# A change to a kernel

A Trainium2 kernel in Tile for eight cores. Each change is traced through the code before it is run; then its result is given, and at the end why.

## The inputs

From the reference program:

~~~python
D_MODEL = 1024
BATCH = 1
SEQ = 1024
DEPTH = 1
PLE_DIM = 256
D_CONF = D_MODEL // 2
D_SC = D_MODEL // 2
N_GROUPS_CONF = 8
N_GROUPS_SC = 8
CONF_KERNEL = 31
SC_KERNEL = 3
FFN_KERNEL = 3
D_FF = 2816
EPS = 1e-6
W_IN_COLS = 2 * D_CONF + 3 * D_SC + 2 * D_MODEL
GRID_W = 64
CTX_LEN = 256
D_MIX = D_MODEL
D_ATTN = D_MIX // 2
D_POOL = D_MIX - D_ATTN
MLA_HEADS = 4
QK_NOPE_DIM = 128
QK_ROPE_DIM = 64
QK_HEAD_DIM = QK_NOPE_DIM + QK_ROPE_DIM
V_HEAD_DIM = D_ATTN // MLA_HEADS
Q_LORA_RANK = 256
KV_LORA_RANK = 128
ROPE_AXIS_DIM = QK_ROPE_DIM // 2
ROPE_BASE = 10000.0
POOL_WINDOWS = (2, 4, 8, 16)
POOL_GROUPS = len(POOL_WINDOWS)
POOL_GROUP_DIM = D_POOL // POOL_GROUPS
Q_BLOCK = 128
NORM_EPS = 1e-6
OFF_CQ = 0
OFF_CKV = OFF_CQ + Q_LORA_RANK
OFF_KR = OFF_CKV + KV_LORA_RANK
OFF_GA = OFF_KR + QK_ROPE_DIM
OFF_PIN = OFF_GA + D_ATTN
OFF_GP = OFF_PIN + D_POOL
D_IN_PROJ = OFF_GP + D_POOL
_drawn_inputs = setup_float32
def setup_float32(seed=0):
    out = dict(first_inputs(seed))
    for name, value in second_inputs(seed + 1).items():
        if name != "x":
            out[name + "_2"] = value
    return out
def setup_float32(seed=0):
    import zlib
    import numpy as np
    out = dict(_drawn_inputs(seed))
    spreads = {}
    factors = {'b_gate': 8.0,
     'conv_a_b': 4.79,
     'ln_a_g': 3.21,
     'ln_a_b': 8.0,
     'conv_f_b': 6.214,
     'g_ple': 7.987,
     'ctx_2': 8.0,
     'c_ctx_2': 8.0,
     'b_mod_2': 5.488,
     'norm_g_2': 3.107,
     'q_lora_g_2': 8.0,
     'w_uq_2': 4.478,
     'kv_lora_g_2': 8.0,
     'q_norm_g_2': 8.0,
     'k_norm_g_2': 8.0,
     'pool_scale_2': 4.412}
    for name, (base, spread) in spreads.items():
        noise = np.random.default_rng([zlib.crc32(name.encode()), seed]).standard_normal(out[name].shape)
        drawn = base * np.exp(spread * noise) if base else spread * noise
        out[name] = __import__('jax').numpy.asarray(drawn.astype(out[name].dtype))
    for name, factor in factors.items():
        out[name] = (out[name] * factor).astype(out[name].dtype)
    return out
def setup_inputs():
    return {k: jnp.asarray(v).astype(jnp.bfloat16) for k, v in setup_float32(0).items()}
~~~

## The kernel

This version passes the check below. Parts that the changes do not touch are left out, as marked.

~~~python
import numpy as np
from concourse import mybir, bass
BF = mybir.dt.bfloat16
FP = mybir.dt.float32
HF = mybir.dt.float16
I32 = mybir.dt.int32
ACT = mybir.ActivationFunctionType
OP = mybir.AluOpType
AX = mybir.AxisListType
EPS = 1e-6
ALL8 = ("core_a", "core_b", "hbm")
GROUPS = [list(range(8))]
# ... lines 13 to 22 left out
def _tables():
    t = np.zeros((8, 128, 1 + 512 + 512), np.float32)
    pos = np.arange(1024)
    inv = 10000.0 ** (-np.arange(16, dtype=np.float32) / 16)
    ar = (pos // 64)[:, None].astype(np.float32) * inv
    ac = (pos % 64)[:, None].astype(np.float32) * inv
    ang = np.concatenate([ar, ar, ac, ac], -1)
    cos, sin = np.cos(ang), np.sin(ang)
    d = np.arange(128) % 64
    for c in range(8):
        t[c, :, 0] = 0.0 if c == 0 else 1.0
        rows = 128 * c + np.arange(128)
        j = np.arange(128)
        qr = (j % 8) * 128 + 16 * c + j // 8
        t[c, :, 1:129] = cos[rows][:, d].T
        t[c, :, 129:257] = sin[rows][:, d].T
        t[c, :, 257:385] = cos[qr][:, d].T
        t[c, :, 385:513] = sin[qr][:, d].T
        for g, w in enumerate((2, 4, 8, 16)):
            lo = np.clip(rows - w // 2, 0, 1024)
            hi = np.clip(rows - w // 2 + w, 0, 1024)
            t[c, :, 513 + 128 * g : 641 + 128 * g] = 1.0 / (hi - lo)
    return t
def _rot():
    m = np.zeros((128, 128), np.float16)
    for b in (0, 64):
        for h in (0, 32):
            for i in range(16):
                m[b + h + 16 + i, b + h + i] = -1.0
                m[b + h + i, b + h + 16 + i] = 1.0
    return m
def kernel(tc, ins, outs):
    nc = tc.nc
    pid = nc.partition_id()
# ... lines 57 to 67 stand in the diff
        return ap.unsqueeze(2).to_broadcast([ap.shape[0], ap.shape[1], n])
    def midb(ap, k):
        return ap.unsqueeze(1).to_broadcast([ap.shape[0], k, ap.shape[1]])
    def kview(ap, cols):
        return ap.rearrange("(k p) n -> p k n", p=128)[:, :, cols]
    def preload(name):
        S.preload_act_table_set(name)
    TANH, LNEXP, GELU = "exp_and_others", "natural_log_exp_and_others", "gelu_apprx_tanh_and_others"
    preload(TANH)
    pvs_ = {}
    for t in "ABCD":
        pvs_[t] = st([128, 128], BF, "pv" + t)
        V.memset(pvs_[t][:], 0.0)
    ones = st([128, 128], BF, "ones")
    V.memset(ones[:], 1.0)
    ident = st([128, 128], BF, "ident")
    ident16 = st([128, 128], HF, "ident16")
    G.affine_select(out=ident[:], in_=ones[:], pattern=[[1, 128]], compare_op=OP.is_equal, fill=0.0, base=0,
                    channel_multiplier=-1)
    V.tensor_copy(ident16[:], ident[:])
    ident2 = st([128, 128], BF, "ident2")
    V.tensor_scalar(ident2[:], ident[:], 2.0, None, OP.mult)
    epsc = st([128, 3], FP, "epsc")
    V.memset(epsc[:, 0:1], EPS)
    V.memset(epsc[:, 1:2], EPS * EPS)
    V.memset(epsc[:, 2:3], 192 * EPS)
    def onesc(v, name):
        t = st([128, 128], BF, name)
        V.memset(t[:], v)
        return t
    o1024, o512, o256, o128, ohalf = (onesc(v, "o%d" % i) for i, v in
                                      enumerate((1.0 / 1024, 1.0 / 512, 1.0 / 256, 1.0 / 128, 0.5)))
    omask = st([128, 2, 128], BF, "omask")
# ... lines 101 to 103 left out
    W = {}
    col = {}
    def wload(key, src, k, n):
        t = wp.tile([128, 4096], BF, name="w_" + key, tag="w")
        v = t[:, 0 : k * n].rearrange("p (k n) -> p k n", k=k)
        nc.sync.dma_start(out=v, in_=src)
        W[key] = v
    rows = {t: 0 for t in "ABCD"}
    def vec(t, key, ap):
# ... lines 113 to 115 left out
        col[key] = (t, r)
        rows[t] = r + n
        assert rows[t] <= 128, rows
    def vrow(t, key, ap):
        vec(t, key, ap.rearrange("(r c) -> r c", c=128))
    def flatw(key):
        return ins[key][0].rearrange("k (t c) -> (k t) c", c=128)
    s1g = tc.sbuf_pool(name="s1", bufs=1)
    s1 = s1g.__enter__()
    x = ins["x"][0]
    tab = st([128, 1025], FP, "tab")
    tv = tab_d[:, :, :]
    ctxr = st([32, 1024], BF, "ctxr")
    pr = st([128, 256], BF, "pr")
# ... lines 130 to 168 left out
    for key, src in (("gq", "q_norm_g_2"), ("gk", "k_norm_g_2")):
# ... lines 170 to 193 left out
    def pt(n, w, dt=FP):
        t = psp.tile([128, 512], FP, name="mm", tag="mm")
        v = t[:] if dt == FP else t[:].bitcast(dt)
        return v[:, 0 : n * w].rearrange("p (n w) -> p n w", n=n)
    def stat(w, n=1):
        t = pss.tile([128, 512], FP, name="st", tag="st")
        return t[:, 0:w] if n == 1 else t[:, 0 : n * w].rearrange("p (n w) -> p n w", n=n)
    def mm(out, pairs):
        n = len(pairs)
        for i, (a, b) in enumerate(pairs):
            T.matmul(out, a, b, start=(i == 0), stop=(i == n - 1))
    def zmm(key, mt, out, rhs, K=8):
        w = W[key]
        mm(out, [(w[:, k, mt * 128 : mt * 128 + 128], rhs(k)) for k in range(K)])
    def rsqrt(out, in_, eps, scale=None):
# ... lines 209 to 220 left out
    def lnexp(out, in_, bias):
        sh = list(out.shape)
        t = sb.tile([128, 512], FP, name="lnt", tag="lnt", bufs=2)[0 : sh[0], 0 : int(np.prod(sh[1:]))]
        if len(sh) == 3:
            t = t.rearrange("p (a b) -> p a b", a=sh[1])
        S.activation(t, in_, ACT.Ln, bias=bias)
        S.activation(out, t, ACT.Exp, scale=-0.5)
    pvT = {t: sb.tile([128, 128], FP, name="pvT" + t) for t in "ABCD"}
    def pv_ready(t):
        ps = pt(1, 128, BF)[:, 0, :]
        T.transpose(ps, pvs_[t][:], ident[:])
        V.tensor_copy(pvT[t][:], ps)
    def pcol(key, i=0, n=1):
        t, r = col[key]
        return pvT[t][:, r + i : r + i + n]
# ... lines 236 to 252 left out
        ps = pt(2, 160)
# ... lines 254 to 265 left out
        G.affine_select(out=da[:, :, ct, :], in_=bcast(pvT["B"][:, ct : ct + 121 : 4], 128),
                        pattern=[[0, 31], [1, 128]], compare_op=OP.is_equal, fill=0.0, base=0, channel_multiplier=-1)
    db = st([128, 12, 128], BF, "db")
    G.affine_select(out=db[:], in_=bcast(pcol("conv_b_w", 0, 12), 128), pattern=[[0, 12], [1, 128]],
                    compare_op=OP.is_equal, fill=0.0, base=0, channel_multiplier=-1)
# ... lines 271 to 277 left out
        ps = pt(2, 158)
# ... lines 279 to 282 left out
        ps = pt(2, 158)
# ... lines 284 to 286 left out
    ps = pt(8, 128, BF)
# ... lines 288 to 294 left out
        ps = pt(2, 130)
# ... lines 296 to 301 left out
        ps = pt(2, 128)
# ... lines 303 to 312 left out
        ps = pt(2, 130)
# ... lines 314 to 317 left out
    ps = pt(4, 128)
# ... lines 319 to 322 left out
    ps = pt(4, 128)
# ... lines 324 to 329 left out
        ps = pt(4, 128)
# ... lines 331 to 341 left out
    sq = st([128, 4, 128], BF, "sq")
# ... lines 343 to 347 left out
    rs = st([128, 128], FP, "rs_ln")
    rsqrt(rs[:], var, EPS)
    V.tensor_tensor(c[:], c[:], midb(rs[:], 4), OP.mult)
# ... lines 351 to 353 left out
    for ct in range(4):
        S.activation(ta[:, ct, :], c[:, ct, :], ACT.Tanh, scale=lng_h[:, ct : ct + 1], bias=lng_h[:, 4 + ct : 5 + ct])
        V.tensor_scalar(c[:, ct, :], c[:, ct, :], pcol("ln_a_g", ct), pcol("ln_a_b", ct), OP.mult, OP.add)
    V.scalar_tensor_tensor(as16[:], ta[:], 1.0, c[:], OP.add, OP.mult)
# ... lines 358 to 361 left out
    for g in range(2):
        es = slice(4 * g, 4 * g + 4)
        pa = pt(4, 128)
        pb = pt(4, 128)
        for i in range(4):
            zmm("bout", 4 * g + i, pb[:, i, :], lambda k: s16[:, k, :], K=4)
        V.scalar_tensor_tensor(m2[:, es, :], tgb[:, es, :], 1.0, pb, OP.add, OP.mult)
        for i in range(4):
            zmm("aout", 4 * g + i, pa[:, i, :], lambda k: as16[:, k, :], K=4)
        V.scalar_tensor_tensor(m1[:, es, :], tga[:, es, :], 1.0, pa, OP.add, OP.mult)
        V.scalar_tensor_tensor(m16[:, es, :], m1[:, es, :], 0.5, m2[:, es, :], OP.mult, OP.add)
    pv_ready("C")
    preload(LNEXP)
    cur["p"] = sb
    x1 = sb.tile([128, 8, 128], FP, name="x1", tag="x13")
    sqt = st([128, 8, 128], BF, "sqt")
# ... lines 378 to 380 left out
    ss = stat(128)
    for g in range(2):
        es = slice(4 * g, 4 * g + 4)
        ps = pt(4, 128)
        for i in range(4):
            zmm("wo%d" % g, i, ps[:, i, :], lambda k: m16[:, k, :])
        V.scalar_tensor_tensor(x1[:, es, :], ps, 0.5, xT[:, es, :], OP.mult, OP.add)
        S.activation(sqt[:, es, :], x1[:, es, :], ACT.Square)
        G.tensor_tensor(xg[:, es, :], x1[:, es, :], bcast(pcol("g_ffn", 4 * g, 4), 128), OP.mult)
        for k in range(4 * g, 4 * g + 4):
            T.matmul(ss, o1024[:], sqt[:, k, :], start=(k == 0), stop=(k == 7))
    lnexp(rsf[:], ss, epsc[:, 0:1])
    preload(GELU)
    s1g.__exit__(None, None, None)
    s2g = tc.sbuf_pool(name="s2", bufs=1, reuse_waits="tile")
    s2 = s2g.__enter__()
    cur["p"] = s2
    h2g = s2.tile([128, 2, 8, 512], HF, name="h2g", tag="big")
    with tc.collective(replica_groups=GROUPS, shared_outs=[h2g[:]], sems=2) as cx:
        for g in range(2):
            es = slice(4 * g, 4 * g + 4)
            V.tensor_tensor(h2[:, es, :], xg[:, es, :], midb(rsf[:], 4), OP.mult)
            inc = cx.remote_dma_broadcast_einops(h2g[:, g], h2[:, es, :].rearrange("p k w -> p (k w)"),
                                                 remote_sem=cx.sems[g], repeat="R p f -> S p R f")
        for g in range(2):
            cx.wait_inc(cx.sems[g], inc, acquire=[h2g[:, g]])
    dn = wp.tile([128, 4096], BF, name="w_dn", tag="w")[:, 0:3072].rearrange("p (k n) -> p k n", k=3)
    V.tensor_copy(dn[:, 0, 0:1], h2g[:, 1, 7, 0:1])
# ... lines 409 to 414 stand in the diff
        wload("pg%d" % i, kview(ins["w_ple_gate"][0], slice(512 * i, 512 * i + 512)), 8, 512)
    w2 = ins["w_in_2"][0]
    t = wp.tile([128, 4096], BF, name="w2a", tag="w")
    wq = t[:].rearrange("p (k n) -> p k n", k=8)
    nc.sync.dma_start(out=wq[:, :, 0:448], in_=kview(w2, slice(0, 448)))
    nc.sync.dma_start(out=wq[:, :, 448:512], in_=kview(w2, slice(384, 448)))
    wload("pin", kview(w2, slice(960, 1472)), 8, 512)
    t = wp.tile([128, 4096], BF, name="wsm", tag="w")
    wuq = t[:, 0:1536].rearrange("p (k n) -> p k n", k=2)
    wukv = t[:, 1536:2560]
    wpool = t[:, 2560:3072].rearrange("p (g n) -> p g n", g=4)
    rotm = t[:, 3072:3200].bitcast(HF)
    nc.sync.dma_start(out=wuq, in_=ins["w_uq_2"][0].rearrange("(k p) n -> p k n", p=128))
    nc.sync.dma_start(out=wukv, in_=ins["w_ukv_2"][0])
    nc.sync.dma_start(out=wpool, in_=ins["w_pool_2"][0].rearrange("g p n -> p g n"))
# ... lines 430 to 437 stand in the diff
    cc = pcol("c_2", 0, 16)
    S.activation(ct_[:], cc, ACT.Tanh, scale=0.5)
    V.scalar_tensor_tensor(ct_[:], ct_[:], 1.0, cc, OP.add, OP.mult)
    V.tensor_scalar(cs[:].rearrange("p k j -> p j k"), ct_[:].rearrange("p (j k) -> p j k", j=2), 0.5, None, OP.mult)
    sx = st([32, 1], FP, "sx")
    V.scalar_tensor_tensor(sqt[0:32].rearrange("p a b -> p (a b)"), ctxr[:], 1.0, ctxr[:], OP.mult, OP.mult, accum_out=sx[:])
    rc_ = st([32, 1], FP, "rc_")
    rsqrt(rc_[:], sx[:], EPS, 1.0 / 1024)
    dc = st([32, 32], HF, "dc")
    V.tensor_scalar(dc[:], ident16[0:32, 0:32], rc_[:], None, OP.mult)
    ps = pt(3, 2)
    for m in range(3):
        mm(ps[:, m, :], [(mod_w[:, k, m * 128 : m * 128 + 128], cs[:, k, :]) for k in range(8)])
    modl = st([128, 6], FP, "modl")
    V.tensor_copy(modl[:].rearrange("p (m j) -> p m j", j=2), ps)
    cx32 = st([128, 8, 32], FP, "cx32")
    ps = pt(8, 32)
    for k in range(8):
        T.matmul(ps[:, k, :], ctxr[:, k * 128 : k * 128 + 128], dc[:], start=(k == 0), stop=(k == 7))
    V.tensor_copy(cx32[:], ps)
    modg = st([128, 8, 6], FP, "modg")
# ... lines 459 to 464 stand in the diff
    ff = st([128, 3, 1024], BF, "ff")
    MW = (128, 128, 96)
    def up_mm(ps, mt, h, c, ks):
        w = MW[mt]
        for k in ks:
            T.matmul(ps[0:w, :], W["up%d" % (k // 4)][:, k % 4, h, 128 * mt : 128 * mt + w],
                     h2g[:, k // 4, 4 * c : 4 * c + 4, (k % 4) * 128 : (k % 4) * 128 + 128],
                     start=(k == 0), stop=(k == 7))
    def cfw(k, mt):
        return pcol("cfw%d" % k, mt) if mt < 2 else pcol("cfwt", k)
    def gate_copy(pg, mt, c):
        w = MW[mt]
        S.copy(gs[0:w, mt, 2 + 512 * c : 514 + 512 * c], pg[0:w, :])
    def gate_tail(pv, mt, c):
        w = MW[mt]
        o = 512 * c
        fg = s2.tile([128, 512], FP, name="fg", tag="fg", bufs=2)
        ge = s2.tile([128, 512], FP, name="ge", tag="ge", bufs=2)
        b = pcol("cfb", mt) if mt < 2 else pcol("cfb2")
        V.tensor_scalar(fg[0:w, :], gs[0:w, mt, o : o + 512], cfw(0, mt)[0:w], b[0:w], OP.mult, OP.add)
        for k in (1, 2):
            V.scalar_tensor_tensor(fg[0:w, :], gs[0:w, mt, o + k : o + k + 512], cfw(k, mt)[0:w], fg[0:w, :],
                                   OP.mult, OP.add)
        S.activation(ge[0:w, :], fg[0:w, :], ACT.Gelu_apprx_tanh)
        V.tensor_tensor(ff[0:w, mt, o : o + 512], ge[0:w, :], pv[0:w, :], OP.mult)
    def bank():
        return pt(1, 512)[:, 0, :]
# ... lines 492 to 497 left out
    for n in range(6):
        c, mt = divmod(n, 3)
        if c == 0:
            pg, pv = b0[mt]
        else:
            pg, pv = bank(), bank()
            up_mm(pg, mt, 0, 1, range(8))
            up_mm(pv, mt, 1, 1, range(8))
        gate_copy(pg, mt, c)
        if todo:
# ... lines 508 to 518 stand in the diff
                for i in range(4):
                    m = 4 * g + i
                    ps = bank()
                    for kt in range(3):
                        w = MW[kt]
                        T.matmul(ps, dn[0:w, kt, m * 128 : m * 128 + 128], ff[0:w, kt, 512 * c : 512 * c + 512],
                                 start=(kt == 0), stop=(kt == 2))
                    dst = part[g][:, 4 * c : 4 * c + 4, 128 * i : 128 * i + 128]
                    src = ps.rearrange("p (r w) -> p r w", r=4)
                    if i % 2 == 0:
                        S.copy(dst, src)
                    else:
                        V.tensor_copy(dst, src)
            inc = cx.remote_dma_broadcast_einops(red[g][:], part[g], remote_sem=cx.sems[g],
# ... lines 533 to 573 stand in the diff
    for g in range(2):
# ... lines 575 to 580 stand in the diff
        for k in range(4 * g, 4 * g + 4):
            T.matmul(ss, o1024[:], sqt[:, k, :], start=(k == 0), stop=(k == 7))
    lnexp(rsf[:], ss, epsc[:, 0:1])
    preload(TANH)
    for g in range(2):
        es = slice(4 * g, 4 * g + 4)
        V.tensor_tensor(h3[:, es, :], xg[:, es, :], midb(rsf[:], 4), OP.mult)
    x3 = sb.tile([128, 8, 128], FP, name="x3", tag="x13")
    tp = s2.tile([128, 8, 128], FP, name="tp")
    ss1, ss2 = stat(128), stat(128)
    for g in range(2):
        ps = pt(4, 128)
        es = slice(4 * g, 4 * g + 4)
        for i in range(4):
            zmm("pg%d" % g, i, ps[:, i, :], lambda k: h3[:, k, :])
        S.activation(tp[:, es, :], ps, ACT.Tanh, scale=0.5)
    preload(LNEXP)
    for g in range(2):
        es = slice(4 * g, 4 * g + 4)
        V.scalar_tensor_tensor(tp[:, es, :], tp[:, es, :], 1.0, pvs[:, es, :], OP.add, OP.mult)
        V.tensor_tensor(x3[:, es, :], x2[:, es, :], tp[:, es, :], OP.add)
        S.activation(sqt[:, es, :], x3[:, es, :], ACT.Square)
        G.tensor_tensor(xg[:, es, :], x3[:, es, :], bcast(gfs[:, es], 128), OP.mult)
    mm(ss1, [(o1024[:], sqt[:, k, :]) for k in range(8)])
    mm(ss2, [(ogf[:, k, :], sqt[:, k, :]) for k in range(8)])
# ... lines 606 to 613 stand in the diff
        V.tensor_tensor(hh[:, es, 0:128], xg[:, es, :], bcast(mod[:, es, 0], 128), OP.add)
    s2g.__exit__(None, None, None)
# ... lines 616 to 787 stand in the diff
        Sx = {}
        def scores(h):
            s = Sx[h] = pa.tile([128, 1536], FP, name="Sx", tag="S")
            kv = KVp[h // 2]
            o = 160 * (h % 2)
            for (c0, n) in ((0, 512), (512, 512), (1024, 256)):
                r = c0 // 128
                if n == 512:
                    kn_, kr_ = kv[:, r : r + 4, o : o + 128], kv[:, r : r + 4, 320:448]
                else:
                    kn_, kr_ = kv[:, :, o + 128 : o + 160], kv[:, :, 448:480]
                mm(s[:, c0 : c0 + n], [(qn[:, h, :], kn_), (qrr[:, h, :], kr_)])
        P, sm, mx = {}, {}, {}
        def rowmax(h):
            mx[h] = s3.tile([128, 1], FP, name="mx", tag="mx", bufs=3)
            V.tensor_reduce(mx[h][:], Sx[h][:, 0:1280], AX.X, OP.max, negate=True)
        def expo(h):
            P[h] = s3.tile([128, 1280], HF, name="P", tag="P", bufs=3)
            sm[h] = s3.tile([128, 1], FP, name="sm", tag="sm", bufs=3)
            S.activation(P[h][:], Sx[h][:, 0:1280], ACT.Exp, bias=mx[h][:], accum_out=sm[h][:])
        def norm(h):
            V.reciprocal(sm[h][:], sm[h][:])
            V.tensor_scalar(P[h][:], P[h][:], sm[h][:], None, OP.mult)
        def transp(h):
            PT = s3.tile([128, 10, 128], HF, name="PT", tag="PT", bufs=2)
            for g in range(2):
                pq = pa.tile([128, 512], FP, name="pq", tag="q")
                pv_ = pq[:].bitcast(HF)[:, 0:640].rearrange("p (n w) -> p n w", n=5)
                for i in range(5):
                    t = 5 * g + i
                    T.transpose(pv_[:, i, :], P[h][:, t * 128 : t * 128 + 128], ident16[:])
                if g == 0:
                    V.tensor_copy(PT[:, 0:5, :], pv_)
# ... lines 821 to 834 stand in the diff
                for n, k in enumerate(ks):
                    T.matmul(o, br[:, k, :], wog[g][:, k, :], start=(first and n == 0), stop=(last and n == len(ks) - 1))
# ... lines 837 to 874 stand in the diff
                V.tensor_copy(yr[:, 0:512], o)
            else:
                S.copy(yr[:, 512:1024], o)
        with tc.collective(replica_groups=GROUPS, shared_outs=[fin[0], fin[1]], sems=2) as cx:
            for g in range(2):
                inc = cx.remote_dma_broadcast_einops(fin[g], yr[:, 512 * g : 512 * g + 512], remote_sem=cx.sems[g],
                                                     repeat="R p f -> S p R f")
            for g in range(2):
                cx.wait_inc(cx.sems[g], inc, acquire=[fin[g]])
        for g in range(2):
# ... lines 885 to 887 stand in the diff
~~~

## The check

Each version is built for the chip and then run in the instruction-level simulator with its race detector on. The run must end, and the outputs must be finite and agree with the reference within bounds. A version can fail by a data race, a semaphore race, a deadlock, NaN or inf, wrong values, a read of memory that it has not written, or a refusal by the build. The simulator fills memory that was never written with NaN and refuses most reads of bytes that still belong to an earlier tile. Tile gives a tile its slot at its first write; tiles of one tag take their slots in the order in which the code first writes them, while other ready work may be reordered; a deadlock over slots is found when the kernel is built. The race detector takes semaphore waits and drains, with what follows from them, as order. Queue order serves between TensorE's matmuls and transposes, except in the row-tile case below; on another engine it does not order a compute instruction's write after an earlier compute instruction's read, whatever the distance. It also counts as data races, when nothing orders them, two engines on one PSUM bank and 32-partition quadrant, reads included; two matmuls from different row tiles of one tiling mode into one bank and quadrant; and two Pool instructions in which different Q7 cores both read or both write the same 16 partitions, the cores being counted from each operand's start partition. A wait on an engine's compute instruction covers its earlier compute instructions. Most reads of SBUF or PSUM bytes last written under another tensor's name are refused, padding included.

## Change 1, to the kernel above

~~~diff
--- before.py
+++ after.py
@@ -57,11 +57,13 @@
     tab_d = nc.inline_tensor(_tables(), name="tables")
     rot_d = nc.inline_tensor(_rot(), name="rotm")
     with tc.sbuf_pool(name="sb", bufs=1) as sb, tc.sbuf_pool(name="wp", bufs=11) as wp:
-        with tc.manual_schedule(engines={mybir.EngineType.Activation, mybir.EngineType.Pool}):
-            _body(tc, nc, pid, tab_d, rot_d, sb, wp, ins, outs)
+        _body(tc, nc, pid, tab_d, rot_d, sb, wp, ins, outs)
 def _body(tc, nc, pid, tab_d, rot_d, sb, wp, ins, outs):
     V, S, G, T = nc.vector, nc.scalar, nc.gpsimd, nc.tensor
     cur = {"p": sb}
+    E = mybir.EngineType
+    order = tc.manual_schedule(engines={E.Activation, E.Pool})
+    order.__enter__()
     def st(shape, dt, name):
         return cur["p"].tile(shape, dt, name=name)
     def bcast(ap, n):
@@ -409,6 +411,8 @@
     wd = ins["w_down"][0]
     nc.sync.dma_start(out=dn[:, 0:2, :], in_=wd[0:256, :].rearrange("(k p) n -> p k n", p=128))
     nc.sync.dma_start(out=dn[0:96, 2, :], in_=wd[256:352, :])
+    for i in range(2):
+        wload("out%d" % i, kview(ins["w_out_2"][0], slice(512 * i, 512 * i + 512)), 8, 512)
     wload("ple", ins["w_ple"][0].rearrange("(k p) n -> p k n", p=128), 2, 1024)
     nc.sync.dma_start(out=tab[:, 1:], in_=tv[bass.ds(pid, 1), :, 1:].rearrange("a p f -> (a p) f"))
     for i in range(2):
@@ -430,8 +434,6 @@
     nc.sync.dma_start(out=rotm, in_=rot_d[:, :])
     wload("ga", kview(w2, slice(448, 960)), 8, 512)
     wload("gp", kview(w2, slice(1472, 1984)), 8, 512)
-    for i in range(2):
-        wload("out%d" % i, kview(ins["w_out_2"][0], slice(512 * i, 512 * i + 512)), 8, 512)
     cur["p"] = sb
     ct_ = st([128, 16], FP, "ct_")
     cs = st([128, 8, 2], HF, "cs")
@@ -459,6 +461,33 @@
     with tc.collective(replica_groups=GROUPS, shared_outs=[modg[:]], sems=1) as cx:
         inc = cx.remote_dma_broadcast_einops(modg[:], modl[:], remote_sem=cx.sems[0], repeat="R p f -> S p R f")
         cx.wait_inc(cx.sems[0], inc, acquire=[modg[:]])
+    mod = sb.tile([128, 24, 2], FP, name="mod")
+    scg = sb.tile([128, 8, 2], FP, name="scg")
+    V.tensor_tensor(mod[:], modg[:].rearrange("p r (m j) -> p (r m) j", j=2), bcast(pcol("bmod", 0, 24), 2), OP.add)
+    V.scalar_tensor_tensor(scg[:], mod[:, 8:16, :], 1.0, bcast(pcol("norm_g_2", 0, 8), 2), OP.add, OP.mult)
+    cur["p"] = sb
+    hh = st([128, 8, 160], HF, "hh")
+    V.tensor_tensor(cx32[:], cx32[:], bcast(scg[:, :, 1], 32), OP.mult)
+    V.tensor_tensor(hh[:, :, 128:160], cx32[:], bcast(mod[:, 0:8, 1], 32), OP.add)
+    gfs = st([128, 8], FP, "gfs")
+    V.tensor_tensor(gfs[:], scg[:, :, 0], pcol("g_final", 0, 8), OP.mult)
+    gf2 = st([128, 8], FP, "gf2")
+    V.tensor_tensor(gf2[:], pcol("g_final", 0, 8), pcol("g_final", 0, 8), OP.mult)
+    ogf = st([128, 8, 128], HF, "ogf")
+    V.tensor_scalar(ogf[:], bcast(gf2[:], 128), 1.0 / 1024, None, OP.mult)
+    edg = st([128, 10, 64], HF, "edg")
+    qrr = st([128, 4, 128], HF, "qrr")
+    gk2 = st([128, 2], FP, "gk2")
+    V.tensor_scalar(gk2[:, 0:1], pcol("gk"), float(np.sqrt(192.0)), None, OP.mult)
+    V.tensor_scalar(gk2[:, 1:2], pcol("gk2"), float(np.sqrt(192.0)), None, OP.mult)
+    gB = st([128, 1024], HF, "gB")
+    for g in range(2):
+        ps = pt(4, 128)
+        for i in range(4):
+            dg = s2.tile([128, 128], HF, name="dg", tag="dg", bufs=2)
+            V.tensor_scalar(dg[:], ident16[:], mod[:, 16 + 4 * g + i, 0:1], None, OP.mult)
+            mm(ps[:, i, :], [(ones[:], dg[:])])
+        S.copy(gB[:, 512 * g : 512 * g + 512], ps.rearrange("p n w -> p (n w)"))
     cur["p"] = s2
     gs = st([128, 3, 1026], FP, "gs")
     V.memset(gs[:, :, 0:2], 0.0)
@@ -508,11 +537,15 @@
             gate_tail(*todo)
         todo = (pv, mt, c)
     gate_tail(*todo)
+    wog = []
+    for g in range(2):
+        w = W["out%d" % g].bitcast(HF)
+        for k in range(8):
+            G.tensor_tensor(w[:, k, :], W["out%d" % g][:, k, :], gB[:, 512 * g : 512 * g + 512], OP.mult)
+        wog.append(w)
     part_ = s2.tile([128, 2, 8, 512], HF, name="part", tag="big")
     part = [part_[:, i] for i in range(2)]
     red = [s2.tile([128, 8, 512], HF, name="red%d" % i) for i in range(2)]
-    mod = sb.tile([128, 24, 2], FP, name="mod")
-    scg = sb.tile([128, 8, 2], FP, name="scg")
     with tc.collective(replica_groups=GROUPS, shared_outs=[red[0][:], red[1][:]], sems=2) as cx:
         for g in range(2):
             for c in range(2):
@@ -533,41 +566,19 @@
                                                  rearrange="R p S f -> S p R f")
         for g in range(2):
             cx.wait_inc(cx.sems[g], inc, acquire=[red[g][:]])
-    V.tensor_tensor(mod[:], modg[:].rearrange("p r (m j) -> p (r m) j", j=2), bcast(pcol("bmod", 0, 24), 2), OP.add)
-    V.scalar_tensor_tensor(scg[:], mod[:, 8:16, :], 1.0, bcast(pcol("norm_g_2", 0, 8), 2), OP.add, OP.mult)
-    cur["p"] = sb
-    hh = st([128, 8, 160], HF, "hh")
-    V.tensor_tensor(cx32[:], cx32[:], bcast(scg[:, :, 1], 32), OP.mult)
-    V.tensor_tensor(hh[:, :, 128:160], cx32[:], bcast(mod[:, 0:8, 1], 32), OP.add)
-    gfs = st([128, 8], FP, "gfs")
-    V.tensor_tensor(gfs[:], scg[:, :, 0], pcol("g_final", 0, 8), OP.mult)
-    gf2 = st([128, 8], FP, "gf2")
-    V.tensor_tensor(gf2[:], pcol("g_final", 0, 8), pcol("g_final", 0, 8), OP.mult)
-    ogf = st([128, 8, 128], HF, "ogf")
-    V.tensor_scalar(ogf[:], bcast(gf2[:], 128), 1.0 / 1024, None, OP.mult)
-    gk2 = st([128, 2], FP, "gk2")
-    V.tensor_scalar(gk2[:, 0:1], pcol("gk"), float(np.sqrt(192.0)), None, OP.mult)
-    V.tensor_scalar(gk2[:, 1:2], pcol("gk2"), float(np.sqrt(192.0)), None, OP.mult)
-    gB = st([128, 1024], HF, "gB")
-    for g in range(2):
-        ps = pt(4, 128)
-        for i in range(4):
-            dg = s2.tile([128, 128], HF, name="dg", tag="dg", bufs=2)
-            V.tensor_scalar(dg[:], ident16[:], mod[:, 16 + 4 * g + i, 0:1], None, OP.mult)
-            mm(ps[:, i, :], [(ones[:], dg[:])])
-        S.copy(gB[:, 512 * g : 512 * g + 512], ps.rearrange("p n w -> p (n w)"))
-    pT = s2.tile([128, 2, 128], BF, name="pT")
-    ps = pt(2, 128, BF)
-    for k in range(2):
-        T.transpose(ps[:, k, :], pr[:, k * 128 : k * 128 + 128], ident[:])
-    S.copy(pT[:], ps)
+    preload(LNEXP)
     pvs = s2.tile([128, 8, 128], FP, name="pvs")
-    for g in range(2):
-        ps = pt(4, 128)
-        for i in range(4):
-            zmm("ple", 4 * g + i, ps[:, i, :], lambda k: pT[:, k, :], K=2)
-        S.activation(pvs[:, 4 * g : 4 * g + 4, :], ps, ACT.Copy, scale=0.5)
-    preload(LNEXP)
+    def ple():
+        pT = s2.tile([128, 2, 128], BF, name="pT")
+        ps = pt(2, 128, BF)
+        for k in range(2):
+            T.transpose(ps[:, k, :], pr[:, k * 128 : k * 128 + 128], ident[:])
+        S.copy(pT[:], ps)
+        for g in range(2):
+            ps = pt(4, 128)
+            for i in range(4):
+                zmm("ple", 4 * g + i, ps[:, i, :], lambda k: pT[:, k, :], K=2)
+            S.activation(pvs[:, 4 * g : 4 * g + 4, :], ps, ACT.Copy, scale=0.5)
     x2 = s2.tile([128, 8, 128], FP, name="x2")
     h3 = s2.tile([128, 8, 128], HF, name="h3")
     ss = stat(128)
@@ -575,6 +586,8 @@
         es = slice(4 * g, 4 * g + 4)
         ps = pt(4, 128)
         mm(ps.rearrange("p n w -> p (n w)"), [(ident16[:], red[g][:, s, :]) for s in range(8)])
+        if g == 0:
+            ple()
         V.tensor_tensor(x2[:, es, :], ps, x1[:, es, :], OP.add)
         S.activation(sqt[:, es, :], x2[:, es, :], ACT.Square)
         G.tensor_tensor(xg[:, es, :], x2[:, es, :], bcast(pcol("g_ple", 4 * g, 4), 128), OP.mult)
@@ -606,8 +619,16 @@
     e1 = st([128, 128], FP, "e1")
     S.activation(e1[:], ss1, ACT.Identity, scale=epsc[:, 0:1], bias=epsc[:, 1:2])
     V.tensor_tensor(e1[:], e1[:], ss2, OP.add)
+    rs3 = st([128, 128], FP, "rs3")
+    l3 = st([128, 128], FP, "l3")
+    S.activation(l3[:], ss1, ACT.Ln, bias=epsc[:, 0:1])
     lnexp(rsf[:], e1[:], 0.0)
-    rs3 = st([128, 128], FP, "rs3")
+    S.activation(rs3[:], l3[:], ACT.Exp, scale=-0.5)
+    pshalf = st([128, 4], FP, "pshalf")
+    V.tensor_scalar(pshalf[:], pcol("pool_scale_2", 0, 4), 0.5, None, OP.mult)
+    V.memset(qrr[:], 0.0)
+    V.memset(edg[:, 0:1, :], 0.0)
+    V.memset(edg[:, 9:10, :], 0.0)
     for g in range(2):
         es = slice(4 * g, 4 * g + 4)
         V.tensor_tensor(xg[:, es, :], xg[:, es, :], midb(rsf[:], 4), OP.mult)
@@ -616,172 +637,167 @@
     s3g = tc.sbuf_pool(name="s3", bufs=1, reuse_waits="tile")
     s3 = s3g.__enter__()
     cur["p"] = s3
-    def lat(n0, n, w, okey, gkey, out, name):
-        ps = pt(n, w)
-        for i in range(n):
-            mm(ps[:, i, :], [(wq[:, k, n0 + i * 128 : n0 + i * 128 + 128], hh[:, k, 0:w]) for k in range(8)])
-        sq = st([128, n, w], BF, name + "sq")
-        S.activation(sq[:], ps, ACT.Square)
-        rs = st([128, w], FP, name + "rs")
-        def fin():
-            ss = stat(w)
-            mm(ss, [(okey[:], sq[:, i, :]) for i in range(n)])
-            lnexp(rs[:], ss, epsc[:, 0:1])
-            for i in range(n):
-                V.scalar_tensor_tensor(out[:, i, :], ps[:, i, :], pcol(gkey, i), rs[:], OP.mult, OP.mult)
-        return fin
+    order.__exit__(None, None, None)
+    order = tc.manual_schedule(engines={E.Activation, E.Pool, E.PE, E.DVE})
+    order.__enter__()
+    def wqmm(out, n0, w):
+        mm(out, [(wq[:, k, n0 : n0 + 128], hh[:, k, 0:w]) for k in range(8)])
+    def zpin(i):
+        zmm("pin", i, upin[:, i, :], lambda k: hh[:, k, 0:128])
     ckv = st([128, 160], HF, "ckv")
     cq = st([128, 256], HF, "cq")
-    krp_g = [st([128, 480], HF, "GB%d" % g) for g in range(2)]
-    lat(256, 1, 160, o128, "kv_lora_g_2", ckv[:].unsqueeze(1), "ckv")()
+    GB = [st([128, 480], HF, "GB%d" % g) for g in range(2)]
+    cqg = st([128, 8, 256], HF, "cqg")
+    ed = st([128, 64], HF, "ed")
+    KVp = [st([128, 8, 480], HF, "KV%d" % g) for g in range(2)]
+    KVc = st([128, 8, 160], HF, "KVc")
+    ps_cq = pt(2, 128)
+    for i in range(2):
+        wqmm(ps_cq[:, i, :], 128 * i, 128)
+    sq_cq = st([128, 2, 128], BF, "sq_cq")
+    S.activation(sq_cq[:], ps_cq, ACT.Square)
+    ps_ckv = pt(1, 160)[:, 0, :]
+    wqmm(ps_ckv, 256, 160)
     krp = pt(1, 160)[:, 0, :]
-    mm(krp, [(wq[:, k, 384:512], hh[:, k, :]) for k in range(8)])
-    lat(0, 2, 128, o256, "q_lora_g_2", cq[:].rearrange("p (n w) -> p n w", n=2), "cq")()
+    wqmm(krp, 384, 160)
+    ss = stat(128)
+    mm(ss, [(o256[:], sq_cq[:, i, :]) for i in range(2)])
+    rcq = st([128, 128], FP, "rcq")
+    lnexp(rcq[:], ss, epsc[:, 0:1])
+    sq_ckv = st([128, 160], BF, "sq_ckv")
+    S.activation(sq_ckv[:], ps_ckv, ACT.Square)
+    ss = stat(160)
+    mm(ss, [(o128[:], sq_ckv[:])])
+    rckv = st([128, 160], FP, "rckv")
+    lnexp(rckv[:], ss, epsc[:, 0:1])
+    for i in range(2):
+        V.scalar_tensor_tensor(cq[:, 128 * i : 128 * i + 128], ps_cq[:, i, :], pcol("q_lora_g_2", i), rcq[:],
+                               OP.mult, OP.mult)
+    kr16 = st([128, 160], HF, "kr16")
+    V.tensor_scalar(kr16[:], krp, gk2[:, 1:2], None, OP.mult)
     krs = st([128, 160], BF, "krs")
     S.activation(krs[:], krp, ACT.Square)
-    U = st([128, 4, 144], FP, "U")
-    upin = pt(4, 128)
-    for i in range(4):
-        zmm("pin", i, upin[:, i, :], lambda k: hh[:, k, 0:128])
-    ed = st([128, 64], HF, "ed")
-    edv = ed[:].rearrange("p (g e) -> p g e", g=4)
-    V.tensor_copy(edv[:, :, 0:8], upin[:, :, 0:8])
-    V.tensor_copy(edv[:, :, 8:16], upin[:, :, 120:128])
-    edg = st([128, 10, 64], HF, "edg")
-    V.memset(edg[:, 0:1, :], 0.0)
-    V.memset(edg[:, 9:10, :], 0.0)
+    ps_rot = pt(1, 128)[:, 0, :]
+    mm(ps_rot, [(rotm, kr16[:, 0:128])])
+    krt = st([128, 128], FP, "krt")
+    V.tensor_tensor(krt[:], kr16[:, 0:128], tab[:, 1:129], OP.mult)
+    V.scalar_tensor_tensor(ckv[:], ps_ckv, pcol("kv_lora_g_2"), rckv[:], OP.mult, OP.mult)
+    krr = st([128, 160], FP, "krr")
+    V.tensor_tensor(krr[:, 0:128], ps_rot, tab[:, 129:257], OP.mult)
+    V.tensor_copy(krr[:, 128:160], kr16[:, 128:160])
+    V.tensor_tensor(krr[:, 0:128], krr[:, 0:128], krt[:], OP.add)
+    ksq = st([128, 4, 160], BF, "ksq")
     kps = []
-    ksq = st([128, 4, 160], BF, "ksq")
     for g in range(2):
         ps = pt(2, 160)
         for i in range(2):
             h = 2 * g + i
             mm(ps[:, i, :], [(wukv[:, 256 * h : 256 * h + 128], ckv[:])])
         kps.append(ps)
-    cqg = st([128, 8, 256], HF, "cqg")
-    def rope(src16, n, cos, sin, out, name):
-        ps = pt(1, n * 128)[:, 0, :]
-        mm(ps, [(rotm, src16)])
-        t1 = st([128, n, 128], FP, name + "1")
-        s3_ = src16.rearrange("p (n w) -> p n w", n=n)
-        V.tensor_tensor(t1[:], s3_, midb(cos, n), OP.mult)
-        o3 = out.rearrange("p (n w) -> p n w", n=n)
-        V.tensor_tensor(o3, ps.rearrange("p (n w) -> p n w", n=n), midb(sin, n), OP.mult)
-        V.tensor_tensor(o3, o3, t1[:], OP.add)
-    kr16 = st([128, 160], HF, "kr16")
-    V.tensor_scalar(kr16[:], krp, gk2[:, 1:2], None, OP.mult)
-    krr = st([128, 160], FP, "krr")
-    rope(kr16[:, 0:128], 1, tab[:, 1:129], tab[:, 129:257], krr[:, 0:128], "kro")
-    V.tensor_copy(krr[:, 128:160], kr16[:, 128:160])
-    KVp = [st([128, 8, 480], HF, "KV%d" % g) for g in range(2)]
-    KVc = st([128, 8, 160], HF, "KVc")
-    rk = st([128, 2, 160], FP, "rk0"), st([128, 2, 160], FP, "rk1")
-    with tc.collective(replica_groups=GROUPS, shared_outs=[cqg[:], edg[:, 1:9, :], KVp[0][:], KVp[1][:], KVc[:]], sems=5) as cx:
-        i3 = cx.remote_dma_broadcast_einops(cqg[:], cq[:], remote_sem=cx.sems[3], repeat="R p f -> S p R f")
-        i4 = cx.remote_dma_broadcast_einops(edg[:, 1:9, :], ed[:], remote_sem=cx.sems[4], repeat="R p f -> S p R f")
+        S.activation(ksq[:, 2 * g : 2 * g + 2, :], ps, ACT.Square)
+    upin = pt(4, 128)
+    rk = []
+    for g in range(2):
+        ss = stat(160, 2)
+        T.matmul(ss, ones[:], ksq[:, 2 * g : 2 * g + 2, :], start=True, stop=False)
+        T.matmul(ss, ohalf[:], midb(krs[:], 2), start=False, stop=True)
+        rk.append(st([128, 2, 160], FP, "rk%d" % g))
+        lnexp(rk[g][:], ss, epsc[:, 2:3])
+        V.scalar_tensor_tensor(GB[g][:, 0:320].rearrange("p (h w) -> p h w", h=2), kps[g], gk2[:, 0:1], rk[g][:],
+                               OP.mult, OP.mult)
+        for j in range(2):
+            sl = slice(64 * j, 64 * j + 64)
+            V.tensor_tensor(GB[g][sl, 320:480], krr[sl, :], rk[g][sl, j, :], OP.mult)
+    zpin(0)
+    zpin(1)
+    with tc.collective(replica_groups=GROUPS, shared_outs=[cqg[:], edg[:, 1:9, :], KVp[0][:], KVp[1][:], KVc[:]],
+                       sems=5) as cx:
+        def send(i, dst, src):
+            return cx.remote_dma_broadcast_einops(dst, src, remote_sem=cx.sems[i], repeat="R p f -> S p R f")
+        i0 = send(0, cqg[:], cq[:])
+        i1 = send(1, KVp[0][:], GB[0][:])
+        i1 = send(2, KVp[1][:], GB[1][:])
+        cx.wait_inc(cx.sems[0], i0, acquire=[cqg[:]])
+        cqs = st([128, 2, 16, 8], HF, "cqs")
+        for k in range(2):
+            V.tensor_copy(cqs[:, k, :, :].rearrange("p i n -> p n i"), cqg[:, :, bass.ds(pid * 16 + 128 * k, 16)])
+        cqv = cqs[:].rearrange("p k i n -> p k (i n)")
+        qn_ps = pt(4, 128)
+        qr_ps = pt(2, 128)
+        for h in range(4):
+            mm(qn_ps[:, h, :], [(wuq[:, k, 192 * h : 192 * h + 128], cqv[:, k, :]) for k in range(2)])
+        for h in range(4):
+            sl = slice(64 * (h % 2), 64 * (h % 2) + 64)
+            mm(qr_ps[sl, h // 2, :], [(wuq[:, k, 192 * h + 128 : 192 * h + 192], cqv[:, k, :]) for k in range(2)])
+        zpin(2)
+        zpin(3)
+        edv = ed[:].rearrange("p (g e) -> p g e", g=4)
+        qsq = st([128, 6, 128], BF, "qsq")
+        S.activation(qsq[:, 0:4, :], qn_ps, ACT.Square)
+        S.activation(qsq[:, 4:6, :], qr_ps, ACT.Square)
+        qr16 = st([128, 256], HF, "qr16")
+        V.tensor_scalar(qr16[:].rearrange("p (n w) -> p n w", n=2), qr_ps, pcol("gq2"), None, OP.mult)
+        V.tensor_copy(edv[:, :, 0:8], upin[:, :, 0:8])
+        V.tensor_copy(edv[:, :, 8:16], upin[:, :, 120:128])
+        i4 = send(3, edg[:, 1:9, :], ed[:])
+        i5 = send(4, KVc[:], ckv[:])
         for g in range(2):
-            S.activation(ksq[:, 2 * g : 2 * g + 2, :], kps[g], ACT.Square)
-            ss = stat(160, 2)
-            T.matmul(ss, ones[:], ksq[:, 2 * g : 2 * g + 2, :], start=True, stop=False)
-            T.matmul(ss, ohalf[:], midb(krs[:], 2), start=False, stop=True)
-            lnexp(rk[g][:], ss, epsc[:, 2:3])
-            V.scalar_tensor_tensor(krp_g[g][:, 0:320].rearrange("p (h w) -> p h w", h=2), kps[g], gk2[:, 0:1], rk[g][:],
-                                   OP.mult, OP.mult)
-            for j in range(2):
-                sl = slice(64 * j, 64 * j + 64)
-                V.tensor_tensor(krp_g[g][sl, 320:480], krr[sl, :], rk[g][sl, j, :], OP.mult)
-            i1 = cx.remote_dma_broadcast_einops(KVp[g][:], krp_g[g][:], remote_sem=cx.sems[g], repeat="R p f -> S p R f")
-        i2 = cx.remote_dma_broadcast_einops(KVc[:], ckv[:], remote_sem=cx.sems[2], repeat="R p f -> S p R f")
-        cx.wait_inc(cx.sems[3], i3, acquire=[cqg[:]])
-        cx.wait_inc(cx.sems[4], i4, acquire=[edg[:, 1:9, :]])
-        for g in range(2):
-            cx.wait_inc(cx.sems[g], i1, acquire=[KVp[g][:]])
-        cx.wait_inc(cx.sems[2], i2, acquire=[KVc[:]])
-    lnexp(rs3[:], ss1, epsc[:, 0:1])
-    S.copy(U[:, :, 8:136], upin)
-    cqs = st([128, 2, 16, 8], HF, "cqs")
-    for k in range(2):
-        V.tensor_copy(cqs[:, k, :, :].rearrange("p i n -> p n i"), cqg[:, :, bass.ds(pid * 16 + 128 * k, 16)])
-    cqv = cqs[:].rearrange("p k i n -> p k (i n)")
-    qn_ps = pt(4, 128)
-    qr_ps = pt(2, 128)
-    for h in range(4):
-        mm(qn_ps[:, h, :], [(wuq[:, k, 192 * h : 192 * h + 128], cqv[:, k, :]) for k in range(2)])
-    for h in range(4):
-        sl = slice(64 * (h % 2), 64 * (h % 2) + 64)
-        mm(qr_ps[sl, h // 2, :], [(wuq[:, k, 192 * h + 128 : 192 * h + 192], cqv[:, k, :]) for k in range(2)])
-    qsq = st([128, 6, 128], BF, "qsq")
-    S.activation(qsq[:, 0:4, :], qn_ps, ACT.Square)
-    S.activation(qsq[:, 4:6, :], qr_ps, ACT.Square)
-    qr16 = st([128, 2, 128], HF, "qr16")
-    V.tensor_scalar(qr16[:], qr_ps, pcol("gq2"), None, OP.mult)
+            cx.wait_inc(cx.sems[1 + g], i1, acquire=[KVp[g][:]])
+        cx.wait_inc(cx.sems[3], i4, acquire=[edg[:, 1:9, :]])
+        cx.wait_inc(cx.sems[4], i5, acquire=[KVc[:]])
     ss = stat(128, 4)
     T.matmul(ss.rearrange("p n w -> p (n w)"), ones[:], qsq[:, 0:4, :].rearrange("p n w -> p (n w)"), start=True, stop=False)
     for h in range(4):
         T.matmul(ss[:, h, :], omask[:, h % 2, :], qsq[:, 4 + h // 2, :], start=False, stop=(h == 3))
     rq = st([128, 4, 128], FP, "rq")
     lnexp(rq[:], ss, epsc[:, 2:3])
+    ps_rot = pt(2, 128)
+    mm(ps_rot.rearrange("p n w -> p (n w)"), [(rotm, qr16[:])])
+    qrt = st([128, 2, 128], FP, "qrt")
     qro = st([128, 2, 128], FP, "qro")
-    rope(qr16[:].rearrange("p n w -> p (n w)"), 2, tab[:, 257:385], tab[:, 385:513],
-         qro[:].rearrange("p n w -> p (n w)"), "qro")
+    V.tensor_tensor(qrt[:], qr16[:].rearrange("p (n w) -> p n w", n=2), midb(tab[:, 257:385], 2), OP.mult)
+    V.tensor_tensor(qro[:], ps_rot, midb(tab[:, 385:513], 2), OP.mult)
+    V.tensor_tensor(qro[:], qro[:], qrt[:], OP.add)
     qn = st([128, 4, 128], HF, "qn")
     V.scalar_tensor_tensor(qn[:], qn_ps, pcol("gq"), rq[:], OP.mult, OP.mult)
-    qrr = st([128, 4, 128], HF, "qrr")
-    V.memset(qrr[:], 0.0)
     for j in range(2):
         sl = slice(64 * j, 64 * j + 64)
         V.tensor_tensor(qrr[sl, j:4:2, :], qro[sl], rq[sl, j:4:2, :], OP.mult)
     preload(TANH)
+    U = st([128, 4, 144], FP, "U")
+    S.copy(U[:, :, 8:136], upin)
     sga = st([128, 4, 128], FP, "sga")
     sgp = st([128, 4, 128], FP, "sgp")
-    for key, dst in (("ga", sga), ("gp", sgp)):
-        ps = pt(4, 128)
-        for i in range(4):
-            zmm(key, i, ps[:, i, :], lambda k: hh[:, k, 0:128])
-        S.activation(dst[:], ps, ACT.Tanh, scale=0.5)
-        V.scalar_tensor_tensor(dst[:], dst[:], 1.0, ps, OP.add, OP.mult)
+    ga_ps = pt(4, 128)
+    for i in range(4):
+        zmm("ga", i, ga_ps[:, i, :], lambda k: hh[:, k, 0:128])
+    S.activation(sga[:], ga_ps, ACT.Tanh, scale=0.5)
+    V.scalar_tensor_tensor(sga[:], sga[:], 1.0, ga_ps, OP.add, OP.mult)
     x4 = h2
     G.tensor_tensor(xg[:], x3[:], bcast(pcol("g_final", 0, 8), 128), OP.mult)
     G.tensor_tensor(x4[:], xg[:], midb(rs3[:], 8), OP.mult)
     br = st([128, 8, 128], HF, "br")
-    cT = st([128, 10, 128], HF, "cT")
     ckc = st([128, 8, 32], HF, "ckc")
     G.tensor_copy(ckc[:], KVc[:, :, 128:160])
-    for g in range(2):
-        ps = pt(5, 128, HF)
-        for i in range(5):
-            t = 5 * g + i
-            if t < 8:
-                src = KVc[:, t, 0:128]
-            else:
-                src = ckc[:, 4 * (t - 8) : 4 * (t - 8) + 4, :].rearrange("p r w -> p (r w)")
-            T.transpose(ps[:, i, :], src, ident16[:])
-        V.tensor_copy(cT[:, 5 * g : 5 * g + 5, :], ps)
     eL = edg[:, bass.ds(pid, 1), :].rearrange("p a (g e) -> p (a g) e", g=4)
     eR = edg[:, bass.ds(pid + 2, 1), :].rearrange("p a (g e) -> p (a g) e", g=4)
-    V.tensor_copy(U[:, :, 0:8], eL[:, :, 8:16])
-    V.tensor_copy(U[:, :, 136:144], eR[:, :, 0:8])
+    G.tensor_copy(U[:, :, 0:8], eL[:, :, 8:16])
+    G.tensor_copy(U[:, :, 136:144], eR[:, :, 0:8])
     S1, S2, S3, S4 = (st([128, 4, 144], FP, "S%d" % i) for i in range(4))
-    V.tensor_tensor(S1[:, :, 0:143], U[:, :, 0:143], U[:, :, 1:144], OP.add)
-    V.tensor_tensor(S2[:, 1:4, 0:141], S1[:, 1:4, 0:141], S1[:, 1:4, 2:143], OP.add)
-    V.tensor_tensor(S3[:, 2:4, 0:137], S2[:, 2:4, 0:137], S2[:, 2:4, 4:141], OP.add)
-    V.tensor_tensor(S4[:, 3:4, 0:129], S3[:, 3:4, 0:129], S3[:, 3:4, 8:137], OP.add)
+    G.tensor_tensor(S1[:, :, 0:143], U[:, :, 0:143], U[:, :, 1:144], OP.add)
+    G.tensor_tensor(S2[:, 1:4, 0:141], S1[:, 1:4, 0:141], S1[:, 1:4, 2:143], OP.add)
+    G.tensor_tensor(S3[:, 2:4, 0:137], S2[:, 2:4, 0:137], S2[:, 2:4, 4:141], OP.add)
+    G.tensor_tensor(S4[:, 3:4, 0:129], S3[:, 3:4, 0:129], S3[:, 3:4, 8:137], OP.add)
     pl = st([128, 4, 128], FP, "pl")
     pl16 = st([128, 4, 128], HF, "pl16")
     rc = tab[:, 513:1025].rearrange("p (g w) -> p g w", g=4)
-    for g, Sx in enumerate((S1, S2, S3, S4)):
+    for g, Sk in enumerate((S1, S2, S3, S4)):
         o = 8 - (1 << g)
-        V.tensor_tensor(pl[:, g, :], Sx[:, g, o : o + 128], rc[:, g, :], OP.mult)
-    V.tensor_tensor(pl16[:], pl[:], U[:, :, 8:136], OP.subtract)
-    pshalf = st([128, 4], FP, "pshalf")
-    V.tensor_scalar(pshalf[:], pcol("pool_scale_2", 0, 4), 0.5, None, OP.mult)
+        G.tensor_tensor(pl[:, g, :], Sk[:, g, o : o + 128], rc[:, g, :], OP.mult)
+    G.tensor_tensor(pl16[:], pl[:], U[:, :, 8:136], OP.subtract)
+    cT = st([128, 10, 128], HF, "cT")
     ssg.__exit__(None, None, None)
     psg.__exit__(None, None, None)
-    wog = []
-    for g in range(2):
-        w = W["out%d" % g].bitcast(HF)
-        G.tensor_tensor(w, W["out%d" % g], midb(gB[:, 512 * g : 512 * g + 512], 8), OP.mult)
-        wog.append(w)
     yr = xg[:].rearrange("p a b -> p (a b)").bitcast(BF)
     fin = [wp.tile([128, 4096], BF, name="fin%d" % g, tag="w")[:].rearrange("p (r f) -> p r f", r=8) for g in range(2)]
     with tc.psum_pool(name="pa", bufs=2) as pa:
@@ -821,14 +837,6 @@
                 else:
                     S.copy(PT[:, 5:10, :], pv_)
             return PT
-        def values(h, PT):
-            po = pa.tile([128, 512], FP, name="po", tag="q")
-            mm(po[:, 0:128], [(cT[:, t, :], PT[:, t, :]) for t in range(10)])
-            ol = s3.tile([128, 128], HF, name="ol", tag="ol", bufs=2)
-            S.copy(ol[:], po[:, 0:128])
-            po2 = pa.tile([128, 512], FP, name="po2", tag="q")
-            mm(po2[:, 0:128], [(wukv[:, 256 * h + 128 : 256 * h + 256], ol[:])])
-            V.scalar_tensor_tensor(br[:, h, :], po2[:, 0:128], 0.5, sga[:, h, :], OP.mult, OP.mult)
         def outmm(ks, first, last):
             for g in range(2):
                 o = fo[:, 512 * g : 512 * g + 512]
@@ -837,38 +845,71 @@
                 if first:
                     for i in range(4):
                         T.matmul(o[:, 128 * i : 128 * i + 128], x4[:, 4 * g + i, :], ident16[:], start=False, stop=False)
+        def values1(h, PT):
+            po = pa.tile([128, 512], FP, name="po", tag="q")
+            mm(po[:, 0:128], [(cT[:, t, :], PT[:, t, :]) for t in range(10)])
+            ol = s3.tile([128, 128], HF, name="ol", tag="ol", bufs=2)
+            S.copy(ol[:], po[:, 0:128])
+            return ol
+        def values2(h, ol):
+            po2 = pa.tile([128, 512], FP, name="po2", tag="q")
+            mm(po2[:, 0:128], [(wukv[:, 256 * h + 128 : 256 * h + 256], ol[:])])
+            V.scalar_tensor_tensor(br[:, h, :], po2[:, 0:128], 0.5, sga[:, h, :], OP.mult, OP.mult)
         def pool_out():
             ps = pa.tile([128, 512], FP, name="pp", tag="q")[:].rearrange("p (n w) -> p n w", n=4)
             for g in range(4):
                 mm(ps[:, g, :], [(wpool[:, g, :], pl16[:, g, :])])
             for g in range(4):
                 V.scalar_tensor_tensor(br[:, 4 + g, :], ps[:, g, :], pshalf[:, g : g + 1], sgp[:, g, :], OP.mult, OP.mult)
+        def rows_of_ckv(g):
+            pq = pa.tile([128, 512], FP, name="pc", tag="q")
+            pv_ = pq[:].bitcast(HF)[:, 0:640].rearrange("p (n w) -> p n w", n=5)
+            for i in range(5):
+                t = 5 * g + i
+                src = KVc[:, t, 0:128] if t < 8 else ckc[:, 4 * (t - 8) : 4 * (t - 8) + 4, :].rearrange("p r w -> p (r w)")
+                T.transpose(pv_[:, i, :], src, ident16[:])
+            V.tensor_copy(cT[:, 5 * g : 5 * g + 5, :], pv_)
         scores(0)
-        scores(1)
         rowmax(0)
         expo(0)
+        scores(1)
         rowmax(1)
         expo(1)
+        gp_ps = pa.tile([128, 512], FP, name="gp", tag="q")[:].rearrange("p (n w) -> p n w", n=4)
+        for i in range(4):
+            zmm("gp", i, gp_ps[:, i, :], lambda k: hh[:, k, 0:128])
         norm(0)
+        S.activation(sgp[:], gp_ps, ACT.Tanh, scale=0.5)
+        V.scalar_tensor_tensor(sgp[:], sgp[:], 1.0, gp_ps, OP.add, OP.mult)
+        rows_of_ckv(0)
+        rows_of_ckv(1)
         PT = transp(0)
-        for h in range(4):
-            if h < 2:
-                scores(h + 2)
-                rowmax(h + 2)
-            if h < 3:
-                norm(h + 1)
-            values(h, PT)
-            if h < 2:
-                expo(h + 2)
-            if h == 0:
-                pool_out()
-            if h < 3:
-                PT = transp(h + 1)
-            if h == 1:
-                fo = pa.tile([128, 1536], FP, name="fo", tag="S")
-                outmm((4, 5, 6, 7, 0), True, False)
-            if h >= 1:
-                outmm((h,), False, h == 3)
+        scores(2)
+        rowmax(2)
+        norm(1)
+        ol = values1(0, PT)
+        expo(2)
+        PT = transp(1)
+        values2(0, ol)
+        scores(3)
+        rowmax(3)
+        norm(2)
+        ol = values1(1, PT)
+        expo(3)
+        pool_out()
+        PT = transp(2)
+        values2(1, ol)
+        ol = values1(2, PT)
+        norm(3)
+        fo = pa.tile([128, 1536], FP, name="fo", tag="S")
+        outmm((4, 5, 6, 7, 0), True, False)
+        PT = transp(3)
+        values2(2, ol)
+        outmm((1,), False, False)
+        ol = values1(3, PT)
+        outmm((2,), False, False)
+        values2(3, ol)
+        outmm((3,), False, True)
         for g in range(2):
             o = fo[:, 512 * g : 512 * g + 512]
             if g == 0:
@@ -885,3 +926,4 @@
             nc.sync.dma_start(out=outs[0][0].rearrange("(r p) n -> p r n", p=128)[:, :, 512 * g : 512 * g + 512],
                               in_=fin[g])
     s3g.__exit__(None, None, None)
+    order.__exit__(None, None, None)
~~~

### Trace

1. The hunks in order.
 - Schedule: `manual_schedule` moves from around `_body` into it as `order`, for Activation and Pool.
 - Loads: `out0`/`out1` move ahead of `ple` in tag "w" (11 slots).
 - `mod`, `scg`, `hh`, `gfs`, `gf2`, `ogf`, `gk2`, `gB` move to before the FFN. `edg` and `qrr` are now allocated there, from `sb`.
 - `wog` becomes sixteen Pool multiplies after `gate_tail`.
 - The block after the `red` collective goes, with its `cur["p"] = sb`. `ple()` runs inside the x2 loop.
 - `rs3`, `l3`, `pshalf` and the memsets of `qrr`/`edg` now stand before `s2g.__exit__`.
 - The s3 head is rewritten with PE and DVE also in program order. Sems 0..4 carry cq, GB0, GB1, ed, ckv.
 - Pool windows move to Pool. The attention loop is unrolled with `values1`/`values2`, `rows_of_ckv` and `gp_ps`.

2. Weight slots. From `dn` on the order is dn, out0, out1, ple, pg0, pg1, w2a, pin, wsm, ga, gp, which is eleven tiles, then fin0, fin1. With up0 and up1 still live, nine fit, so ga and gp wait for the up matmuls. No up matmul needs ga or gp, whose first readers are in the last phase. out0/out1 are read by `wog` after `gate_tail(*todo)` and come early in the order. fin1 could fall on out0's slot, but it is first written by the collective after `yr`, and `yr` needs the last `outmm`. No cycle is found here.

3. `wog`. `w = W["out%d" % g].bitcast(HF)` is the same tile; each multiply covers [128, 512], reading bf16 and writing fp16 at the same 2-byte positions. Pool touches only SBUF. Every operand starts at partition 0, so each core keeps its own 16 partitions. gB is written by `S.copy(gB[...])` earlier in the code, from `mod`, which needs the waited `modg`. This is ordered by the tile dependencies.

4. Are the moved `mod`, `hh`, `gk2` fed in time? `modg` is acquired by `cx.wait_inc(cx.sems[0], ...)` just above. `cx32` is copied from PSUM above that. hh[:, :, 128:160] is written early and hh[:, :, 0:128] later: disjoint columns of one tile. `dg` uses `s2`, already open. All have a writer before the read.

5. `ple()` between the g=0 reduction matmul and its reader. The pending x2 bank plus three short-lived ones are wanted. Six up/value tiles from the same tag are held in `b0` at the FFN start (three pairs), although the pool's own line is left out. Each ple bank is drained by ACT in code order. That finds no block.

6. Where do the newly placed tiles live? `st` is `cur["p"].tile(...)`. After the `modg` collective the diff sets `cur["p"] = sb` for hh to gB, then the unchanged `cur["p"] = s2` precedes `gs = st(...)`. Before the change, the block after the `red` collective put `cur["p"] = sb` back; that line left with the moved block. The next printed assignment is `cur["p"] = s3`. Lines 492 to 497 are left out, and nothing printed shows a reset.
 So `e1`, `rs3`, `l3` and `pshalf` come from `s2`. e1 and l3 are finished inside s2: `S.activation(rs3[:], l3[:], ACT.Exp, scale=-0.5)` is the last use of l3.

7. Are rs3 and pshalf read after s2 closes? `s2g.__exit__(None, None, None)` follows the hh loop, then `s3g = tc.sbuf_pool(name="s3", bufs=1, reuse_waits="tile")` takes the space. Later come `G.tensor_tensor(x4[:], xg[:], midb(rs3[:], 8), OP.mult)` and, in `pool_out`, `pshalf[:, g : g + 1]`. Both read tiles of a closed pool. By contrast `edg`, `qrr` and `gk2`, also read in s3, were taken while cur was sb.

8. Can s3 tiles cover those bytes? The printed s2 tiles per partition: big 16384, gs 12312, ff 6144, fg and ge 8192, red 16384, dg 512, pvs 4096, pT 512, x2 4096, h3 2048, tp 4096, or 74776; e1 512 then puts rs3 near 75288 and pshalf near 76312. The printed s3 tiles come to about 77300 bytes (KVp 15360, S1 to S4 9216, P 7680, PT 5120 and the rest). If both pools are laid out in order from one base, PT, one of the last allocated, reaches those offsets. PT is first written before `pool_out`: `transp(0)` and `transp(1)` precede it. Padding and placement are not printed, so exact overlap is not provable. The ownership fault does not depend on which s3 tile lands there, but a simulator refusal needs an overlap.
 Two neighbouring outcomes stay open. If the release of pshalf waits for its late reader, an s3 tile over it blocks in program order, which would be a deadlock; or the builder refuses a use after exit.

9. s3 PSUM in program order, taking six mm slots. ps_cq, ps_ckv, krp, ps_rot, kps0, kps1 fill six. upin, seventh, needs a freed slot, such as that of ps_cq, drained by the cq multiplies earlier on DVE. qn_ps, qr_ps, the second ps_rot and ga_ps can take those of ps_ckv, drained by ckv; krp, drained by kr16 and krs; the first ps_rot, read into krr; and kps0. Each drain is earlier in code. No cycle.

10. Semaphores: five sems, one send each. i1 serves sems[1] and sems[2] through `cx.sems[1 + g]`, with equal increments. i4 waits on sems[3] and i5 on sems[4]. Indices match the sends, and the early cqg wait guards the `cqs` copies. Nothing shared between waits.

11. Attention. Tag S has two slots of three banks, q two of one: eight banks. scores(2) reuses Sx[0] after `expo(0)`; scores(3) reuses Sx[1] after `expo(1)`; fo reuses Sx[2] after `expo(2)`. P has three slots: P3 takes P0's after `transp(0)`. PT has two: PT2 follows `values1(0)`, PT3 follows `values1(1)`. gp_ps is read by ACT and DVE before `rows_of_ckv(1)` reuses its slot. `outmm` (4..7, 0) follows pool_out and values2(0). Order is sound.

12. Pool windows: `G.tensor_copy(U[:, :, 0:8], eL...)` and the sums use SBUF only, from partition 0; U's middle comes from `S.copy(U[:, :, 8:136], upin)`, so Pool does not read PSUM. All S ranges stay below 144.

13. Weighing: the one fault is rs3 and pshalf being taken from s2 and read after it closes and s3 has its space. Certain on the printed lines is the use after exit; the form is less certain. The forecast is a refused read of bytes that belong to another tile, with a slot deadlock or build refusal next, and a small chance that the bytes survive.

Verdict before the run: it reads memory that it has not written, or goes out of bounds (chance of passing: 24 in 100).

### Result

The version deadlocked.

~~~text
concourse.bass_interp.DeadlockException: Deadlock detected!
Core 0, ins I-1607, BassTilePoolBoundary (release boundary of pool s2) from kernel.py::636 deadlocked waiting for instruction I-1854, InstTensorTensor from kernel.py::778 to complete in instruction I-1607
Core 0, ins I-1607, BassTilePoolBoundary (release boundary of pool s2) from kernel.py::636 deadlocked waiting for instruction I-2050, InstTensorScalarPtr from kernel.py::863 to complete in instruction I-1607
Core 0, ins I-1607, BassTilePoolBoundary (release boundary of pool s2) from kernel.py::636 deadlocked waiting for instruction I-2051, InstTensorScalarPtr from kernel.py::863 to complete in instruction I-1607
Core 0, ins I-1607, BassTilePoolBoundary (release boundary of pool s2) from kernel.py::636 deadlocked waiting for instruction I-2383, BassTileRelease from test.py::544 to start in instruction I-1607
Core 0, ins I-1607, BassTilePoolBoundary (release boundary of pool s2) from kernel.py::636 deadlocked waiting for instruction I-2380, BassTileRelease from test.py::544 to start in instruction I-1607
Core 0, ins I-1608, BassTilePoolBoundary (alloc boundary of pool s3) from kernel.py::638 deadlocked waiting for instruction I-1607, BassTilePoolBoundary (release boundary of pool s2) from kernel.py::636 to start in instruction I-1608
Core 0, ins I-164
~~~

## Trying a fix

Steps 6 and 7 found it: I-1607, closing s2 at line 636, waits for I-1854, the x4 multiply reading `rs3` (778), and I-2050 and I-2051, `pool_out` multiplies reading `pshalf` (863). I-1608, s3's opening, waits for I-1607. The message is cut. Both tiles must come from `sb`.

~~~diff
--- before.py
+++ after.py
@@ -620,10 +620,10 @@
     S.activation(e1[:], ss1, ACT.Identity, scale=epsc[:, 0:1], bias=epsc[:, 1:2])
     V.tensor_tensor(e1[:], e1[:], ss2, OP.add)
-    rs3 = st([128, 128], FP, "rs3")
+    rs3 = sb.tile([128, 128], FP, name="rs3")
     l3 = st([128, 128], FP, "l3")
     S.activation(l3[:], ss1, ACT.Ln, bias=epsc[:, 0:1])
     lnexp(rsf[:], e1[:], 0.0)
     S.activation(rs3[:], l3[:], ACT.Exp, scale=-0.5)
-    pshalf = st([128, 4], FP, "pshalf")
+    pshalf = sb.tile([128, 4], FP, name="pshalf")
     V.tensor_scalar(pshalf[:], pcol("pool_scale_2", 0, 4), 0.5, None, OP.mult)
     V.memset(qrr[:], 0.0)
~~~

With both tiles in `sb`, no printed reader of an s2 tile stands after its exit; `e1` and `l3` are finished before it. `sb` grows by 528 bytes per partition before padding. `edg` and `qrr` have moved there out of s3, so the late total should stay near the old one. The risks left are space in the left-out parts and a fault in the rewritten s3 section, which the blocked boundary hid. A pass is more likely than not. Chance of passing: 71 in 100.

The patched version passed the check.

The run confirms that `rs3` and `pshalf` held s2 open; the patched version was not run on a chip. It cures the fault, giving up only 528 bytes of `sb` per partition before padding. "Both tiles must come from `sb`" is too strong: `pshalf` could be made in s3, as before the change. Neither of the two changed lines was tested alone.

## Why change 1 failed

A pool's release boundary waits for the readers of its tiles. The rule comes from the message and from Tile, where a tile's release depends on all its accessors. Before the change, the block after the `red` collective set `cur["p"] = sb` ahead of `rs3`, and `pshalf` was made after `cur["p"] = s3`. The readers in `pool_out` write `br`, an s3 tile, so they need the pool whose opening waits for s2. The `x4` multiply names no printed s3 tile: the message shows that s2's release waits for it, but the printed part does not show what holds it. Pool's program order behind work on s3 tiles is the likely reason.

On a chip. The build stops while the instructions are being ordered, so no program exists and nothing reaches a chip.

The trace in hindsight. Steps 6 and 7 found the cause. Step 8 went wrong in its weighing: "If the release of pshalf waits for its late reader, an s3 tile over it blocks in program order, which would be a deadlock" was left as a side case. Step 13 then preferred "a refused read of bytes that belong to another tile". That assumed an exit frees the bytes whatever reads remain, but a late reader holds the release.

Step 8's byte sums were not needed: the message shows the wait at the pool boundary, not at an overlapping tile. Its figure of 74776 for s2 adds up, with `h2g` and `part` counted once because they share the one slot of tag "big", but the offsets it derives decide nothing here.

The trace named no second fault, and the patched version showed none.

To carry over. When a block that sets the current pool is moved, check which pool each later allocation through it now uses. A tile read after its pool's exit holds the release boundary, and if its reader needs the next pool, or must follow work that does, while that pool's opening waits for the release, the build deadlocks.
